# Attention: reworked schedule of the score-maximum blocks and of the transposed row of maxima, with a second slot for that row in PSUM

A Trainium2 kernel in raw Bass, reviewed for correctness before it was run.

## The reference

~~~python
import jax, jax.numpy as jnp
from jax import lax
import numpy as np
D_MODEL = 1024
BATCH = 1
SEQ = 1024
DEPTH = 2
GRID_W = 64
CTX_LEN = 256
Q_BLOCK = 128
ROPE_BASE = 10000.0
RMS_EPS = 1e-6
LN_EPS = 1e-5
MLA_HEADS = 8
MLA_Q_LORA = 384
MLA_KV_LORA = 256
MLA_NOPE = 64
MLA_ROPE = 32
MLA_V = 64
MLA_QK = MLA_NOPE + MLA_ROPE
MLA_SCALE = MLA_QK ** -0.5
HEAD_DIM = 64
GQA_HEADS = 8
GQA_KV_HEADS = 2
GQA_GROUP = GQA_HEADS // GQA_KV_HEADS
GQA_SCALE = HEAD_DIM ** -0.5
MIX_WIDTH = MLA_HEADS * MLA_V + GQA_HEADS * HEAD_DIM
IN_SPLITS = (MLA_Q_LORA,
             MLA_Q_LORA + MLA_KV_LORA,
             MLA_Q_LORA + MLA_KV_LORA + MLA_ROPE,
             MLA_Q_LORA + MLA_KV_LORA + MLA_ROPE + GQA_HEADS * HEAD_DIM,
             MLA_Q_LORA + MLA_KV_LORA + MLA_ROPE + (GQA_HEADS + GQA_KV_HEADS) * HEAD_DIM)
IN_COLS = MLA_Q_LORA + MLA_KV_LORA + MLA_ROPE + (GQA_HEADS + 2 * GQA_KV_HEADS) * HEAD_DIM
N_GROUPS = 4
EXPERTS_PER_GROUP = 8
N_EXPERTS = N_GROUPS * EXPERTS_PER_GROUP
TOP_K = 2
D_FF_EXPERT = 512
MOE_BLOCK = 128
ALPHA = (2.0 * DEPTH) ** 0.25
BETA = (8.0 * DEPTH) ** -0.25
kernel_name = "hybrid_mla_gqa_hmoe_diffusion_block"
def rms_norm(x, g):
    xf = x.astype(jnp.float32)
    y = xf * lax.rsqrt(jnp.mean(jnp.square(xf), axis=-1, keepdims=True) + RMS_EPS)
    return (y * g).astype(x.dtype)
def layer_norm(x, g, b):
    xf = x.astype(jnp.float32)
    mu = jnp.mean(xf, axis=-1, keepdims=True)
    var = jnp.mean(jnp.square(xf - mu), axis=-1, keepdims=True)
    return ((xf - mu) * lax.rsqrt(var + LN_EPS) * g + b).astype(x.dtype)
def modulate(x, shift, scale):
    return x * (1 + scale) + shift
def rope_1d(x, ang):
    d2 = ang.shape[-1]
    cos = jnp.cos(ang)[:, None, :]
    sin = jnp.sin(ang)[:, None, :]
    xf = x.astype(jnp.float32)
    x1, x2 = xf[..., :d2], xf[..., d2:]
    return jnp.concatenate([x1 * cos - x2 * sin, x2 * cos + x1 * sin], axis=-1).astype(x.dtype)
def rope_2d(x, row, col):
    half = x.shape[-1] // 2
    inv = ROPE_BASE ** (-(jnp.arange(0, half, 2, dtype=jnp.float32) / half))
    return jnp.concatenate([rope_1d(x[..., :half], row[:, None] * inv),
                            rope_1d(x[..., half:], col[:, None] * inv)], axis=-1)
def blocked_attention(q, k, v, scale):
    B, L, Hk, G, Dq = q.shape
    nb = L // Q_BLOCK
    qb = jnp.moveaxis(q.reshape(B, nb, Q_BLOCK, Hk, G, Dq), 1, 0)
    def one_block(qblk):
        s = jnp.einsum('bqhgd,bkhd->bhgqk', qblk, k, preferred_element_type=jnp.float32) * scale
        p = jax.nn.softmax(s, axis=-1)
        return jnp.einsum('bhgqk,bkhd->bqhgd', p.astype(v.dtype), v)
    o = lax.map(one_block, qb)
    return jnp.moveaxis(o, 0, 1).reshape(B, L, Hk * G * v.shape[-1])
def mixer_inputs(h, p_attn, row, col):
    w_in, g_q_a, w_q_b, g_kv_a, w_kv_b, g_gq, g_gk = p_attn
    B, L, _ = h.shape
    z = h @ w_in
    q_a, kv_a, k_rope, gq, gk, gv = jnp.split(z, IN_SPLITS, axis=-1)
    q = (rms_norm(q_a, g_q_a) @ w_q_b).reshape(B, L, MLA_HEADS, MLA_QK)
    q_nope, q_rope = q[..., :MLA_NOPE], q[..., MLA_NOPE:]
    kv = (rms_norm(kv_a, g_kv_a) @ w_kv_b).reshape(B, L, MLA_HEADS, MLA_NOPE + MLA_V)
    k_nope, v_mla = kv[..., :MLA_NOPE], kv[..., MLA_NOPE:]
    k_rope = k_rope.reshape(B, L, 1, MLA_ROPE)
    gq = rms_norm(gq.reshape(B, L, GQA_HEADS, HEAD_DIM), g_gq)
    gk = rms_norm(gk.reshape(B, L, GQA_KV_HEADS, HEAD_DIM), g_gk)
    gv = gv.reshape(B, L, GQA_KV_HEADS, HEAD_DIM)
    if row is not None:
        q_rope = rope_2d(q_rope, row, col)
        k_rope = rope_2d(k_rope, row, col)
        gq = rope_2d(gq, row, col)
        gk = rope_2d(gk, row, col)
    q_mla = jnp.concatenate([q_nope, q_rope], axis=-1)[:, :, :, None, :]
    k_mla = jnp.concatenate([k_nope, jnp.broadcast_to(k_rope, (B, L, MLA_HEADS, MLA_ROPE))], axis=-1)
    q_gqa = gq.reshape(B, L, GQA_KV_HEADS, GQA_GROUP, HEAD_DIM)
    return q_mla, k_mla, v_mla, q_gqa, gk, gv
def moe_ffn(h, w_grp, b_grp, w_exp, b_exp, w_gate, w_up, w_down):
    T, D = h.shape
    lg = (h @ w_grp + b_grp).astype(jnp.float32)
    pg = jax.nn.softmax(lg, axis=-1)
    g_star = jnp.argmax(lg, axis=-1)
    p_star = jnp.take_along_axis(pg, g_star[:, None], axis=-1)
    le = (h @ w_exp + b_exp).astype(jnp.float32).reshape(T, N_GROUPS, EXPERTS_PER_GROUP)
    le_g = jnp.take_along_axis(le, g_star[:, None, None], axis=1)[:, 0]
    top_v, top_i = lax.top_k(le_g, TOP_K)
    weights = (p_star * jax.nn.softmax(top_v, axis=-1)).astype(h.dtype)
    expert_id = g_star[:, None] * EXPERTS_PER_GROUP + top_i
    A = T * TOP_K
    flat_e = expert_id.reshape(A)
    order = jnp.argsort(flat_e)
    sorted_e = flat_e[order]
    counts = jnp.bincount(flat_e, length=N_EXPERTS)
    padded = (counts + MOE_BLOCK - 1) // MOE_BLOCK * MOE_BLOCK
    pad_end = jnp.cumsum(padded)
    pad_start = pad_end - padded
    start = jnp.cumsum(counts) - counts
    dest_sorted = pad_start[sorted_e] + jnp.arange(A) - start[sorted_e]
    n_blocks = -(-A // MOE_BLOCK) + N_EXPERTS
    slot_tok = jnp.zeros((n_blocks * MOE_BLOCK,), jnp.int32).at[dest_sorted].set(order // TOP_K)
    block_e = jnp.minimum(jnp.searchsorted(pad_end, jnp.arange(n_blocks) * MOE_BLOCK, side='right'),
                          N_EXPERTS - 1)
    xb = h[slot_tok].reshape(n_blocks, MOE_BLOCK, D)
    def expert_block(args):
        xblk, e = args
        return (jax.nn.silu(xblk @ w_gate[e]) * (xblk @ w_up[e])) @ w_down[e]
    yb = lax.map(expert_block, (xb, block_e)).reshape(n_blocks * MOE_BLOCK, D)
    dest = jnp.zeros((A,), jnp.int32).at[order].set(dest_sorted)
    y = yb[dest].reshape(T, TOP_K, D)
    return jnp.einsum('tk,tkd->td', weights, y)
def setup_inputs(seed: int = 0) -> dict:
    key = jax.random.key(seed)
    ks = jax.random.split(key, 26)
    f32 = jnp.float32
    L, D = DEPTH, D_MODEL
    def nrm(k, shape, scale):
        return jax.random.normal(k, shape, f32) * scale
    return {
        "x": nrm(ks[0], (BATCH, SEQ, D), 1.0),
        "c": nrm(ks[1], (BATCH, D), 1.0),
        "ctx": nrm(ks[2], (BATCH, CTX_LEN, D), 1.0),
        "c_ctx": nrm(ks[3], (D,), 1.0),
        "w_ada": nrm(ks[4], (L, D, 6 * D), D ** -0.5),
        "b_ada": nrm(ks[5], (L, 6 * D), 0.02),
        "w_in": nrm(ks[6], (L, D, IN_COLS), D ** -0.5),
        "g_q_a": 1.0 + nrm(ks[7], (L, MLA_Q_LORA), 0.02),
        "w_q_b": nrm(ks[8], (L, MLA_Q_LORA, MLA_HEADS * MLA_QK), MLA_Q_LORA ** -0.5),
        "g_kv_a": 1.0 + nrm(ks[9], (L, MLA_KV_LORA), 0.02),
        "w_kv_b": nrm(ks[10], (L, MLA_KV_LORA, MLA_HEADS * (MLA_NOPE + MLA_V)), MLA_KV_LORA ** -0.5),
        "g_gqa_q": 1.0 + nrm(ks[11], (L, HEAD_DIM), 0.02),
        "g_gqa_k": 1.0 + nrm(ks[12], (L, HEAD_DIM), 0.02),
        "w_o": nrm(ks[13], (L, MIX_WIDTH, D), MIX_WIDTH ** -0.5 * BETA),
        "ln1_g": 1.0 + nrm(ks[14], (L, D), 0.02),
        "ln1_b": nrm(ks[15], (L, D), 0.02),
        "w_router_grp": nrm(ks[16], (L, D, N_GROUPS), D ** -0.5),
        "b_router_grp": nrm(ks[17], (L, N_GROUPS), 0.01),
        "w_router_exp": nrm(ks[18], (L, D, N_EXPERTS), D ** -0.5),
        "b_router_exp": nrm(ks[19], (L, N_EXPERTS), 0.01),
        "w_gate": nrm(ks[20], (L, N_EXPERTS, D, D_FF_EXPERT), D ** -0.5),
        "w_up": nrm(ks[21], (L, N_EXPERTS, D, D_FF_EXPERT), D ** -0.5),
        "w_down": nrm(ks[22], (L, N_EXPERTS, D_FF_EXPERT, D), D_FF_EXPERT ** -0.5 * BETA),
        "ln2_g": 1.0 + nrm(ks[23], (L, D), 0.02),
        "ln2_b": nrm(ks[24], (L, D), 0.02),
    }
def reference(x, c, ctx, c_ctx, w_ada, b_ada, w_in, g_q_a, w_q_b, g_kv_a, w_kv_b, g_gqa_q, g_gqa_k,
              w_o, ln1_g, ln1_b, w_router_grp, b_router_grp, w_router_exp, b_router_exp,
              w_gate, w_up, w_down, ln2_g, ln2_b):
    B, S, D = x.shape
    C = ctx.shape[1]
    rows = S // GRID_W
    row = jnp.repeat(jnp.arange(rows, dtype=jnp.float32), GRID_W)
    col = jnp.tile(jnp.arange(GRID_W, dtype=jnp.float32), rows)
    silu_c = jax.nn.silu(c)
    silu_cc = jax.nn.silu(c_ctx)
    xc = ctx
    for l in range(DEPTH):
        last = l == DEPTH - 1
        sh_a, sc_a, ga, sh_f, sc_f, gf = jnp.split((silu_c @ w_ada[l] + b_ada[l])[:, None, :], 6, axis=-1)
        csh_a, csc_a, cga, csh_f, csc_f, cgf = jnp.split(silu_cc @ w_ada[l] + b_ada[l], 6, axis=-1)
        p_attn = (w_in[l], g_q_a[l], w_q_b[l], g_kv_a[l], w_kv_b[l], g_gqa_q[l], g_gqa_k[l])
        qm, km, vm, qg, kg, vg = mixer_inputs(modulate(x, sh_a, sc_a), p_attn, row, col)
        qmc, kmc, vmc, qgc, kgc, vgc = mixer_inputs(modulate(xc, csh_a, csc_a), p_attn, None, None)
        o = jnp.concatenate([
            blocked_attention(qm, jnp.concatenate([kmc, km], axis=1),
                              jnp.concatenate([vmc, vm], axis=1), MLA_SCALE),
            blocked_attention(qg, jnp.concatenate([kgc, kg], axis=1),
                              jnp.concatenate([vgc, vg], axis=1), GQA_SCALE)], axis=-1)
        x = layer_norm(ALPHA * x + ga * (o @ w_o[l]), ln1_g[l], ln1_b[l])
        if not last:
            oc = jnp.concatenate([blocked_attention(qmc, kmc, vmc, MLA_SCALE),
                                  blocked_attention(qgc, kgc, vgc, GQA_SCALE)], axis=-1)
            xc = layer_norm(ALPHA * xc + cga * (oc @ w_o[l]), ln1_g[l], ln1_b[l])
        p_moe = (w_router_grp[l], b_router_grp[l], w_router_exp[l], b_router_exp[l],
                 w_gate[l], w_up[l], w_down[l])
        h = modulate(x, sh_f, sc_f).reshape(B * S, D)
        if last:
            y = moe_ffn(h, *p_moe).reshape(B, S, D)
        else:
            hc = modulate(xc, csh_f, csc_f).reshape(B * C, D)
            y_all = moe_ffn(jnp.concatenate([h, hc], axis=0), *p_moe)
            y = y_all[:B * S].reshape(B, S, D)
            xc = layer_norm(ALPHA * xc + cgf * y_all[B * S:].reshape(B, C, D), ln2_g[l], ln2_b[l])
        x = layer_norm(ALPHA * x + gf * y, ln2_g[l], ln2_b[l])
    return x
_drawn_inputs = setup_inputs
def setup_inputs(seed=0):
    import zlib
    import numpy as np
    out = dict(_drawn_inputs(seed))
    spreads = {}
    factors = {'ctx': 4.284,
     'g_q_a': 8.0,
     'g_kv_a': 8.0,
     'g_gqa_q': 8.0,
     'g_gqa_k': 8.0,
     'b_router_grp': 8.0,
     'b_router_exp': 6.266}
    for name, (base, spread) in spreads.items():
        noise = np.random.default_rng([zlib.crc32(name.encode()), seed]).standard_normal(out[name].shape)
        drawn = base * np.exp(spread * noise) if base else spread * noise
        out[name] = __import__('jax').numpy.asarray(drawn.astype(out[name].dtype))
    for name, factor in factors.items():
        out[name] = (out[name] * factor).astype(out[name].dtype)
    return out
~~~

## The kernel before

This version passed the check below.

Parts that the change does not touch are left out, as marked.

~~~python
import numpy as np
import concourse.bass as bass
from concourse import mybir
from contextlib import ExitStack, contextmanager
F32 = mybir.dt.float32
I32 = mybir.dt.int32
F32R = mybir.dt.float32r
ALU = mybir.AluOpType
ACT = mybir.ActivationFunctionType
AX = mybir.AxisListType
P = 128
D = 1024
SEQ = 1024
CTX = 256
DEPTH = 2
KC = D // P
CT = CTX // P
LT = SEQ // P
NT = CT + LT
GRID_W = 64
ROPE_BASE = 10000.0
RMS_EPS = 1e-6
LN_EPS = 1e-5
H_MLA, QLORA, KVLORA, NOPE, ROPE, VD = 8, 384, 256, 64, 32, 64
QK = NOPE + ROPE
MLA_SCALE = QK ** -0.5
H_GQA, H_KV, HD = 8, 2, 64
GQA_SCALE = HD ** -0.5
HEADS = H_MLA + H_GQA
Z_KR = QLORA + KVLORA
Z_G = Z_KR + ROPE
G_ALL = H_GQA + H_KV
Z_V = Z_G + G_ALL * HD
Z_ALL = Z_V + H_KV * HD
NGRP, PER, NE, TOPK, FF = 4, 8, 32, 2, 512
ALPHA = (2.0 * DEPTH) ** 0.25
BIG = 1.0e30
def n_blocks(tiles):
    return (tiles * P * TOPK + NE * (P - 1)) // P
AD_N, AD_Q, AD_K, AD_BUF = 1024, 256, 2, 4
AD_STEPS = DEPTH * 6 * D // AD_N
NS_FIRST, NS_LATER = 4, 6
NS_EARLY = 4
DEAL = (0, 4, 1, 5, 2, 6, 3, 7)
def split_chunks(ns):
    return sorted(DEAL[KC - ns:])
NB = n_blocks(NT)
NJ = NB + NB % 2 + 2
FAR = 1 << 20
ROUND = 1.5 * P * 2.0 ** 23
LIFT = 2048
PK, PIECES = 4, 6
class Early:
    def __init__(self, nc, cx, layer):
        self.nc, self.cx, self.layer = nc, cx, layer
        self.raw_full = [[nc.alloc_semaphore(f"ex_raw_full{u}{p}{layer}") for p in range(PIECES)] for u in range(2)]
        self.first_full = [[nc.alloc_semaphore(f"ex_first_full{u}{p}{layer}") for p in range(PIECES)] for u in range(2)]
        self.x_loaded = [nc.alloc_semaphore(f"ex_x_loaded{u}{layer}") for u in range(2)]
# ... lines 59 to 63 left out
        self.w_loaded = [nc.alloc_semaphore(f"mr_w_loaded{p}{layer}") for p in range(4)]
        self.next_loaded = nc.alloc_semaphore(f"ex_next_loaded{layer}")
# ... lines 66 to 69 left out
    def right(self, name, shape):
        return self.cx.enter_context(self.nc.sbuf_tensor(f"ex_{name}{self.layer}", shape, F32, side="right"))
# ... lines 72 to 105 left out
def keep_busy(nc, C, bank, times, cols=4):
    for _ in range(times):
        nc.tensor.matmul(bank[:, 0:cols * P], C["ident"][:, :], C["ident"][:, :].unsqueeze(1).to_broadcast([P, cols, P]), start=True, stop=True)
@contextmanager
def semaphores(nc, taken=()):
    got = list(taken)
    def new(name, start=1):
        got.append(nc.alloc_semaphore(name))
# ... lines 114 to 119 left out
def projections(nc, A, S, C, R, layer):
    last_layer = layer == DEPTH - 1
    first_layer = layer == 0
    ZW = Z_ALL // 3
    NS = NS_FIRST if first_layer else NS_LATER
    PLAIN = DEAL[:KC - NS]
    SPLIT = split_chunks(NS)
    HERE = 0 if first_layer else NS_EARLY
    N0 = sum(k < 4 for k in SPLIT)
    ORDER = PLAIN + tuple(SPLIT)
    with ExitStack() as cx:
        new_semaphore = cx.enter_context(semaphores(nc, () if first_layer else (R["next_loaded"],)))
        def sb(name, shape, dt=F32):
            return cx.enter_context(nc.sbuf_tensor(f"{name}{layer}", shape, dt))
        def sem(name, start=1):
            return new_semaphore(f"{name}{layer}", start)
        NQ, NKV = H_MLA * QK, H_MLA * (NOPE + VD)
        w_raw = cx.enter_context(nc.sbuf_tensor(f"w_raw{layer}", [P, NS, Z_ALL], F32, side="right"))
        w_lo = nc.alloc_sbuf_tensor_at(f"w_lo{layer}", [P, NS, Z_ALL], F32R, offset=nc.sbuf_top)
        up_raw = cx.enter_context(nc.sbuf_tensor(f"up_raw{layer}", [P, 3 * NQ + 2 * NKV], F32, side="right"))
        up_lo = nc.alloc_sbuf_tensor_at(f"up_lo{layer}", [P, 3 * NQ + 2 * NKV], F32R, offset=nc.sbuf_top)
        hS = cx.enter_context(nc.sbuf_tensor(f"hS{layer}", [P, NS, P], F32, side="right"))
# ... lines 142 to 166 left out
        T = [sb(f"T{g}_", [P, 2, 4, P], F32R) for g in range(4)]
# ... lines 168 to 170 left out
        tp = [cx.enter_context(nc.psum_tensor(f"tp{b}_{layer}", [P, 4, P], F32)) for b in range(2)]
        zp = cx.enter_context(nc.psum_tensor(f"zp{layer}", [P, 3, 512], F32))
        up = cx.enter_context(nc.psum_tensor(f"up{layer}", [P, 2, 512], F32))
        if first_layer:
# ... lines 175 to 178 left out
            adp = cx.enter_context(nc.psum_tensor(f"adp{layer}", [P, 512], F32))
# ... lines 180 to 210 left out
        PRE, STEPS = 1, 16
        LAST = (0, 2, 1, 3)
        NPREP = 64 if first_layer else 32
# ... lines 214 to 219 left out
        def ad_piece(step, q):
            at = step * AD_N
            w = A["w_ada"][at // (6 * D)].rearrange("(p a) n -> p a n", a=KC)
            return w[:, q * AD_K:(q + 1) * AD_K, at % (6 * D):at % (6 * D) + AD_N]
        @block.sync
        def _(sp):
# ... lines 226 to 350 left out
        def _(act):
# ... lines 352 to 368 left out
            def modulate(t):
# ... lines 370 to 374 left out
                for k in range(4):
                    dst = hP[:, PLAIN.index(k), :] if k in PLAIN else hS[:, SPLIT.index(k), :]
                    nc.scalar.activation(dst, turned_x(k), ACT.Identity,
                                         bias=modt[:, bass.ds(t, 1), 0, k:k + 1].rearrange("p a b -> p (a b)"),
# ... lines 379 to 409 left out
            def take_up(t):
# ... lines 411 to 422 left out
                for n in range(2):
                    nc.scalar.activation(v[:, 4 * n * VD:(4 * n + 4) * VD].rearrange("p (h d) -> p h d", h=4),
                                         kv[n][:, :, NOPE:NOPE + VD], ACT.Copy).then_inc(up_v, 1)
            def take_heads(t, at, order=range(4)):
                for i in at:
                    act.wait_ge(q_stored[order[i]], 16 * t + 1)
                    act.wait_ge(heads_full, 4 * t + i + 2)
# ... lines 430 to 518 left out
        def _(dve):
# ... lines 520 to 533 left out
            def modulate(t):
# ... lines 535 to 539 left out
                for k in range(4, KC):
                    dst = hP[:, PLAIN.index(k), :] if k in PLAIN else hS[:, SPLIT.index(k), :]
                    nc.vector.tensor_scalar(dst, turned_x(k),
                                            modt[:, bass.ds(t, 1), 1, k:k + 1].rearrange("p a b -> p (a b)"),
# ... lines 544 to 574 left out
            def turn_queries(t):
                dve.wait_ge(up_act, 4 * t + 3)
                turn(r_tok[:, 0:H_MLA + 1, :], H_MLA + 1, ROPE // 4, rope_mla)
            def take_heads(t, at, order=range(4)):
                for i in at:
                    dve.wait_ge(hi_done, 4 * t + i + 2)
                    g = order[i]
# ... lines 582 to 707 left out
        def _(pe):
            ident = C["ident"]
            def part_x(t, free):
                pe.wait_ge(x_ready, t + 2)
                for b in range(2):
                    free(b)
                    for k in range(4):
                        ins = nc.tensor.transpose(tp[b][:, k, :], xt[:, bass.ts(4 * b + k, P)], ident[:, :])
                    ins.then_inc(x_full, 1)
            def part_z(t, n, k, w_wait=False):
# ... lines 718 to 723 left out
                if k in PLAIN:
                    i = PLAIN.index(k)
                    if n == 0:
                        if k < 4:
# ... lines 728 to 733 left out
                else:
                    i = SPLIT.index(k)
                    if n == 0:
                        pe.wait_ge(hl, 2 * t + k // 4 + 2)
# ... lines 738 to 744 left out
            def part_qa(t):
                pe.wait_ge(qa_ready, t + 2)
                for b, ks in enumerate(((0, 1, 2), (3, 4))):
                    if not (isinstance(t, int) and t == 0):
                        pe.wait_ge(up_v, 2 * t + b)
                    for n, k in enumerate(ks):
                        ins = nc.tensor.transpose(up[:, b, n * P:(n + 1) * P], qa[:, k, :], ident[:, :])
                    ins.then_inc(qa_full, 1)
            def triple(out, ks, cols):
# ... lines 754 to 758 left out
            def part_up(t):
                HW = 4 * QK
# ... lines 761 to 766 left out
            def part_heads(t, tail=False, between=None, order=range(4)):
# ... lines 768 to 771 left out
                for i, g in enumerate(order):
# ... lines 773 to 778 left out
                    for j, src in enumerate(jobs[g]):
                        ins = nc.tensor.transpose(tp[i % 2][:, j, :], src.rearrange("p h d -> p (h d)"), ident[:, :])
                    ins.then_inc(heads_full, 1)
                    if between:
# ... lines 783 to 794 left out
            if first_layer:
# ... lines 796 to 799 left out
                for n in range(2):
                    for m in range(2):
                        ins = nc.tensor.transpose(tp[0][:, 2 * n + m, :], ad_row[:, n, m * P:(m + 1) * P], ident[:, :])
                ins.then_inc(mod_turned, 1)
                pe.wait_ge(mod_taken, 2)
# ... lines 805 to 851 left out
            part_heads(NT - 1, tail=True, order=LAST)
def attention(nc, A, S, C, R, kept, layer):
    G0 = H_MLA // 2
    first_layer = layer < DEPTH - 1
    U = []
    for pair in range(HEADS // 2):
        if first_layer and pair % 2:
            U.append((pair - 1, 0, 2 * CT, CT))
        for half in range(2):
            U.append((pair, CT + half * LT // 2, LT // 2, NT))
    LATENT = [u for u in range(len(U)) if U[u][3] == NT]
    AT = [sum(unit[3] for unit in U[:u]) for u in range(len(U) + 1)]
    PT, QR, RC = 8, 5, 32
    QB = P // 4
    SC = [(0, 512), (512, 1024), (1024, 1280)]
    def place(u):
        return U[u] + (U[u][2] * P,)
    def ahead(u, k):
        if U[u][3] != NT:
            return []
        n = LATENT.index(u)
        if k < 6 and n + 1 < len(LATENT):
            return [(LATENT[n + 1], k + 2)]
        if k >= 8 and n + 2 < len(LATENT):
            return [(LATENT[n + 2], k - 8)]
        return []
    def context_ahead(u, k):
        if U[u][3] == NT and k in (6, 7) and u + 2 < len(U) and U[u + 2][3] == CT:
            return [(u + 2, k - 6)]
        return []
    def blocks(v):
        return 2 if U[v][3] == CT else 2 * U[v][2]
    def turned(u, k):
        if U[u][3] != NT:
            return []
        n = LATENT.index(u)
        if k == 6 and n + 1 < len(LATENT):
            return ([u + 1] if U[u + 1][3] == CT else []) + [LATENT[n + 1]]
        return []
    early = [0]
    begun = [(v, s) for v in early for s in range(blocks(v))] + [(LATENT[1], s) for s in range(2)]
    T_BEFORE = {(v, s): early.index(v) for v in early for s in range(blocks(v))}
    T_BEFORE.update({(LATENT[1], s): len(early) for s in range(2)})
    turns = list(early)
    BEGUN_BEFORE = {v: sum(blocks(w) for w in early[:early.index(v) + 1]) for v in early}
    for u in range(len(U)):
        for k in range(U[u][3]):
            turns += turned(u, k)
            BEGUN_BEFORE.update({v: len(begun) for v in turned(u, k)})
            begun += ahead(u, k) + context_ahead(u, k)
            T_BEFORE.update({vs: len(turns) for vs in ahead(u, k) + context_ahead(u, k)})
    A_NO = {vs: n for n, vs in enumerate(begun)}
    T_NO = {v: n for n, v in enumerate(turns)}
    assert len(A_NO) == len(begun) == sum(blocks(v) for v in range(len(U))) and len(T_NO) == len(U)
    def rows_set(u):
        return 16 * sum(2 * U[w][2] for w in range(u % QR, u + 1, QR))
    def inverted(u, k):
        if U[u][3] != NT or u == 0:
# ... lines 910 to 917 left out
    PRO = A_NO[LATENT[1], 1] + 1
    with ExitStack() as cx:
        new_semaphore = cx.enter_context(semaphores(nc))
        def sb(n, shape, dt=F32):
            return cx.enter_context(nc.sbuf_tensor(f"at_{n}{layer}", shape, dt))
        def sem(n):
            return new_semaphore(f"at_{n}{layer}", 0)
# ... lines 925 to 936 left out
        ot = sb("ot", [P, 2, 4, P])
        nm = sb("nm", [P, 3, 8])
        nmT = sb("nmT", [8, 2, P], F32R)
        st = cx.enter_context(nc.psum_tensor(f"at_st{layer}", [P, 2, 2, 512], F32))
        sc = cx.enter_context(nc.psum_tensor(f"at_sc{layer}", [P, 1536], F32))
        op = cx.enter_context(nc.psum_tensor(f"at_op{layer}", [P, 512], F32))
# ... lines 943 to 945 left out
        kl_clear = sem("kl_clear")
        a_full, max_done, nm_full, nm_out = sem("a_full"), sem("max_done"), sem("nm_full"), sem("nm_out")
        v_done, acc_done, op_taken = sem("v_done"), sem("acc_done"), sem("op_taken")
        den_kept, dc_loaded, r_kept, r_spread = sem("den_kept"), sem("dc_loaded"), sem("r_kept"), sem("r_spread")
        r_full, den_taken, inv_done, ot_ready, o_stored = sem("r_full"), sem("den_taken"), sem("inv_done"), sem("ot_ready"), [sem(f"o_stored{s}") for s in range(2)]
        block = cx.enter_context(nc.Block())
        def score_bank(n):
            return st[:, :, :, :].rearrange("p b h n -> p (b h n)") if n < PRO and n % 2 else sc
        def sums_done(u):
            return sum(unit[3] - 1 for unit in U[:u + 1])
        def q_there(u, x):
            return 16 * sum((2 if U[w][0] < G0 or x == 0 else 1) * (U[w][3] // NT or 2) for w in range(u % QR, u + 1, QR))
        def stored(u):
            return 16 * sum(U[w][3] // NT or 2 for w in range(u % 2, u, 2))
        def load_q(eng, u, x, part):
            first_pair, t0, na, kb, nq = place(u)
            s, per = u % QR, 2 if kb == CT else 1
            tokens = slice(t0 * P, (t0 + na // per) * P)
            if first_pair >= G0 and x == 1 and part == 0:
                return
            for j in range(per):
                pair, at = first_pair + j, slice(j * na // per, (j + 1) * na // per)
                if pair < G0 and part == 0:
                    src, dst = S["heads1"][:, x, pair, tokens], q[0:NOPE, s, x]
                elif pair < G0:
                    row = 2 * ROPE * (pair % 2)
                    src, dst = S["heads2"][row:row + 2 * ROPE, x, pair // 2, tokens], q[NOPE:QK, s, x]
                else:
                    src, dst = S["heads3"][:, part * (1 - x), pair - G0, tokens], q[part * HD:(part + 1) * HD, s, x]
                eng.dma_start(dst[:, :, at, :].rearrange("p h a n -> p h (a n)").bitcast(F32),
                              src.rearrange("(h d) n -> d h n", h=2)).then_inc(q_loaded[s][x], 16)
        def load_k(eng, pair, x, part):
# ... lines 978 to 982 left out
        def set_row(eng, v, heads):
            pair, t0, na, kb, nq = place(v)
            at, x = (QK, 0) if pair < G0 else (0, 1)
            eng.wait_ge(nm_out, T_NO[v] + 1)
            for h in heads:
                for a in range(na):
                    eng.dma_start(q[at:at + 1, v % QR, x, h, a, :].bitcast(F32),
                                  nmT[2 * a + h:2 * a + h + 1, T_NO[v] % 2, :].bitcast(F32)).then_inc(row_set[v % QR], 16)
        @block.sync
        def _(sp):
            def store(u):
                pair, t0, na, kb, nq = place(u)
                per = 2 if kb == CT else 1
                sp.wait_ge(ot_ready, u + 1)
                for j in range(per):
                    sp.dma_start(S["o_s"][t0:t0 + na // per, :, pair + j, :].rearrange("a p n -> p a n"),
                                 ot[:, u % 2, j * na // per:(j + 1) * na // per, :]).then_inc(o_stored[u % 2], 16)
            load_q(sp, 0, 0, 0)
            load_k(sp, 0, 0, 0)
# ... lines 1002 to 1016 left out
            for u in range(len(U)):
# ... lines 1018 to 1020 left out
                if u + 4 < len(U):
                    for x in range(2):
                        for part in range(2):
                            load_q(sp, u + 4, x, part)
                if pair >= G0 and U[u - 1][0] != pair:
                    part = slice((pair - G0) * KC // 4, (pair - G0 + 1) * KC // 4)
                    sp.dma_start(kept.front[:, :, :, :].rearrange("p a b n -> p (a b n)").rearrange("p (k n) -> p k n", k=KC)[:, part, :],
                                 A["w_o"][layer].rearrange("(a p) n -> p a n", p=P)[:, part, :]).then_inc(kept.w_loaded[pair - G0], 16)
                if pair and U[u - 1][0] != pair and pair + 1 < G0:
                    for x in range(2):
                        for part in range(2):
# ... lines 1032 to 1041 left out
            for s in range(2):
                sp.wait_ge(o_stored[s], stored(len(U) + (s - len(U)) % 2))
        @block.tensor
        def _(pe):
            def begin(v, s):
                pair, t0, na, kb, nq = place(v)
                a, h, n = s // 2, s % 2, A_NO[v, s]
                if kb == CT:
                    pair += s
                if s == 0 or kb == CT:
                    pe.wait_ge(q_loaded[v % QR][0], q_there(v, 0))
                    if pair < G0:
                        pe.wait_ge(k_loaded[pair % 2][0], 32 * (pair // 2 + 1))
                    else:
                        pe.wait_ge(g_loaded[0], 32)
                        pe.wait_ge(q_loaded[v % QR][1], q_there(v, 1))
                if n >= PRO:
                    pe.wait_ge(max_done, n)
                elif n >= 2:
                    pe.wait_ge(max_done, n - 1)
                bank = score_bank(n)
                if T_BEFORE[v, s]:
                    pe.wait_ge(nm_out, T_BEFORE[v, s])
                def parts(a, h):
                    if pair < G0:
                        return q[0:QK, v % QR, 0, h, a, :], km[0:QK, pair % 2, 0, h, :]
                    return q[:, v % QR, 0, h, a, :], kg[:, (pair - G0) // 2, :]
                if kb == CT:
                    for n in range(4):
                        qq, kk = parts(2 * s + n // 2, n % 2)
                        ins = nc.tensor.matmul(bank[:, n * kb * P:(n + 1) * kb * P], qq, kk[:, 0:kb * P], start=True, stop=True)
                elif pair >= G0:
                    for row, x, (lo, hi) in ((0, 0, SC[0]), (HD, 1, SC[1]), (0, 0, SC[2])):
                        ins = nc.tensor.matmul(bank[:, lo:hi], q[row:row + HD, v % QR, x, h, a, :],
                                               kg[row:row + HD, (pair - G0) // 2, lo:hi], start=True, stop=True)
                else:
                    qq, kk = parts(a, h)
                    for lo, hi in SC:
                        ins = nc.tensor.matmul(bank[:, lo:hi], qq, kk[:, lo:hi], start=True, stop=True)
                ins.then_inc(a_full, 1)
            def turn(v):
                na = U[v][2]
                pe.wait_ge(max_done, BEGUN_BEFORE[v])
                if T_NO[v]:
                    pe.wait_ge(nm_out, T_NO[v])
                nc.tensor.transpose(sc[0:2 * na, 1280:1408], nm[:, v % 3, 0:2 * na], C["ident"][:, :]).then_inc(nm_full, 1)
            def scores(u, k):
                pair, t0, na, kb, nq = place(u)
                s, j = u % QR, AT[u] + k
                if k == 0:
                    pe.wait_ge(row_set[s], rows_set(u))
                    pe.wait_ge(q_loaded[s][1], q_there(u, 1))
                    if pair < G0:
                        for p in (pair, pair + 1) if kb == CT else (pair,):
                            pe.wait_ge(k_loaded[p % 2][1], 32 * (p // 2 + 1))
                    else:
                        pe.wait_ge(g_loaded[1], 16)
                if j >= 2:
                    pe.wait_ge(exp_done, j - 1)
                else:
                    pe.wait_ge(max_done, PRO)
                keys = slice(k * P, (k + 1) * P)
                for h in range(2):
                    for p, cols, tiles in ((pair, slice(0, nq), slice(0, na)),) if kb == NT or pair >= G0 else \
                            ((pair, slice(0, nq // 2), slice(0, na // 2)), (pair + 1, slice(nq // 2, nq), slice(na // 2, na))):
                        if pair < G0:
                            K = km[:, p % 2, :, h, keys]
                            passes = [(K[0:QK + 1, 0], q[0:QK + 1, s, 0, h, tiles, :]), (K[0:QK, 0], q[0:QK, s, 1, h, tiles, :]),
                                      (K[0:QK, 1], q[0:QK, s, 0, h, tiles, :])]
                        else:
                            kv = (pair - G0) // 2
                            passes = [(kg[:, kv, keys], q[:, s, 0, h, tiles, :]), (kl[:, kv, keys], q[:, s, 1, h, tiles, :])]
                        for m, (kk, qq) in enumerate(passes):
                            ins = nc.tensor.matmul(st[:, j % 2, h, cols], kk, qq, start=(m == 0), stop=(m == len(passes) - 1))
                ins.then_inc(s_full, 1)
            def context_values(u):
                pair, t0, na, kb, nq = place(u)
                pe.wait_ge(den_taken, u)
                pe.wait_ge(exp_done, AT[u] + kb)
                for p, cols in ((pair, slice(0, nq // 2)), (pair + 1, slice(nq // 2, nq))):
                    for k in range(kb):
                        for h in range(2):
                            col = 2 * p + h if pair < G0 else H_MLA + (pair - G0) // 2
                            ins = nc.tensor.matmul(op[VD * h:VD * h + VD, cols], va[:, k, col * VD:(col + 1) * VD],
                                                   pt[:, (AT[u] + k) % PT, h, cols], start=(k == 0), stop=(k == kb - 1))
                ins.then_inc(v_done, kb)
            def values(u, k):
                pair, t0, na, kb, nq = place(u)
                j = AT[u] + k
                if j == 0:
# ... lines 1132 to 1135 left out
                for h in range(2):
                    col = 2 * pair + h if pair < G0 else H_MLA + (pair - G0) // 2
                    ins = nc.tensor.matmul(op[VD * h:VD * h + VD, 0:nq], va[:, k, col * VD:(col + 1) * VD],
                                           pt[:, j % PT, h, 0:nq], start=(k == 0), stop=(k == kb - 1))
                ins.then_inc(v_done, 1)
            def sums(u):
# ... lines 1142 to 1156 left out
            for s in range(2):
                begin(LATENT[1], s)
            pe.wait_ge(ones_set, 3)
            for u in range(len(U)):
# ... lines 1161 to 1183 left out
        def _(act):
# ... lines 1185 to 1189 left out
                    act.wait_ge(v_done, j - PT + 1)
                    w = max(i for i in range(len(U)) if AT[i] <= j - PT)
                    act.wait_ge(acc_done, sums_done(w - 1) + max(j - PT - AT[w], 1))
                nc.scalar.activation(pt[:, j % PT, :, 0:nq], st[:, j % 2, :, 0:nq], ACT.Exp).then_inc(exp_done, 1)
            def take_values(u):
                nq = U[u][2] * P
                act.wait_ge(v_done, AT[u + 1])
                if u > 1:
                    act.wait_ge(ot_ready, u - 1)
                nc.scalar.activation(raw[:, u % 2, 0:nq], op[:, 0:nq], ACT.Copy).then_inc(op_taken, 1)
            def take_sums(u):
                nq = U[u][2] * P
                act.wait_ge(r_full, u + 1)
                n = nq if u == len(U) - 1 else nq // 2
                nc.scalar.activation(den[:, u % 2, 0:n], op[:, 0:n], ACT.Copy).then_inc(den_taken, 1)
            def take_row(v):
                na, n = U[v][2], T_NO[v]
                act.wait_ge(nm_full, n + 1)
                if n >= 2:
                    w = turns[n - 2]
                    act.wait_ge(row_set[w % QR], rows_set(w))
                nc.scalar.activation(nmT[0:2 * na, n % 2, :], sc[0:2 * na, 1280:1408], ACT.Copy).then_inc(nm_out, 1)
            load_q(act, 0, 0, 1)
            load_k(act, 0, 0, 1)
            ones = C["ones"][:, 0:1]
            for s in range(2):
                if s == 1:
                    load_k(act, 0, 1, 1)
                    load_q(act, 0, 1, 1)
                    load_q(act, 1, 0, 1)
                nc.scalar.activation(km[QK:QK + 1, s, 0].rearrange("p h n -> p (h n)"),
                                     ones[QK:QK + 1, :].to_broadcast([1, 2 * NT * P]), ACT.Copy).then_inc(ones_set, 1)
            act.wait_ge(kl_clear, 1)
            nc.scalar.activation(kl[0:1, :, :].rearrange("p h n -> p (h n)"),
                                 ones[0:1, :].to_broadcast([1, H_KV * NT * P]), ACT.Copy).then_inc(ones_set, 1)
            for v in early:
                take_row(v)
                set_row(act, v, (1,))
            for u, x in ((1, 1), (2, 0), (2, 1)):
                load_q(act, u, x, 1)
            for u in range(len(U)):
                for k in range(U[u][3]):
                    exponential(u, k)
# ... lines 1233 to 1240 left out
        def _(dve):
            def maximum(v, s):
                kb, bank = U[v][3], score_bank(A_NO[v, s])
                dve.wait_ge(a_full, A_NO[v, s] + 1)
                if kb == CT:
                    nc.vector.tensor_reduce(nm[:, v % 3, 4 * s:4 * s + 4], bank[:, 0:4 * kb * P].rearrange("p (n k) -> p n k", n=4),
                                            AX.X, ALU.max, negate=True).then_inc(max_done, 1)
                else:
                    nc.vector.tensor_reduce(nm[:, v % 3, s:s + 1], bank[:, 0:kb * P], AX.X, ALU.max, negate=True).then_inc(max_done, 1)
            def accumulate(u, k):
                nq = U[u][2] * P
# ... lines 1252 to 1335 left out
def mix_and_route(nc, A, S, C, T, LG, early, layer):
# ... lines 1337 to 1340 left out
    NR = NGRP + NE
    WP = 4
    PW = KC // WP
    name = f"{layer}"
    with ExitStack() as cx:
        new_semaphore = cx.enter_context(semaphores(nc))
        def sb(n, shape, dt=F32):
            return cx.enter_context(nc.sbuf_tensor(f"mr_{n}_{name}", shape, dt))
        def sem(n):
            return new_semaphore(f"mr_{n}_{name}", 0)
# ... lines 1351 to 1374 left out
        tp = [cx.enter_context(nc.psum_tensor(f"mr_tp{b}_{name}", [P, 4, P], F32)) for b in range(2)]
        mps = [cx.enter_context(nc.psum_tensor(f"mr_mp{b}_{name}", [P, D], F32)) for b in range(2)]
        rp = cx.enter_context(nc.psum_tensor(f"mr_rp_{name}", [P, 512], F32))
        lp = cx.enter_context(nc.psum_tensor(f"mr_lp_{name}", [P, 512], F32))
# ... lines 1379 to 1482 left out
        def _(pe):
# ... lines 1484 to 1494 left out
            def turn(t):
                pe.wait_ge(h_ready, t + 1)
                for b in range(2):
                    if t > 0:
                        pe.wait_ge(t_taken, 2 * t - 1 + b)
                    for k in range(4):
                        ins = nc.tensor.transpose(tp[b][:, k, :], h[:, bass.ts(4 * b + k, P)], C["ident"][:, :])
                    ins.then_inc(t_full, 1)
            def route(t):
# ... lines 1504 to 1506 left out
                for k in range(KC):
                    at = P // 2 * (k % 2)
                    ins = nc.tensor.matmul(rp[at:at + P // 2, 0:P], w_r[:, k, :], hT[:, k, :], start=(k < 2), stop=(k >= KC - 2))
                ins.then_inc(r_full, 1)
            def join(t):
# ... lines 1512 to 1550 left out
        def _(dve):
# ... lines 1552 to 1607 left out
            rest_o(1)
            nc.vector.tensor_tensor(both[:, :], C["ident"][:, 0:NR], C["ident"][:, P // 2:P // 2 + NR], ALU.add).then_inc(both_ready, 1)
            dve.wait_ge(ln_loaded, 32)
            for t in range(n_tiles):
# ... lines 1612 to 1623 left out
def route_and_experts(nc, A, S, C, tables, R, early, layer):
# ... lines 1625 to 1628 left out
    FC = FF // P
    LO0 = 5
    USES, RUN = 5, 6
    FEWEST = TOPK * (NT if layer < DEPTH - 1 else LT)
    with ExitStack() as cx:
        new_semaphore = cx.enter_context(semaphores(nc, early.semaphores()))
        def sb(n, shape, dt=F32):
            return cx.enter_context(nc.sbuf_tensor(f"ex_{n}{layer}", shape, dt))
        def sem(n, start=1):
            return new_semaphore(f"ex_{n}{layer}", start)
# ... lines 1639 to 1653 left out
        tx = cx.enter_context(nc.psum_tensor(f"ex_tx{layer}", [P, KC, P], F32))
        th = cx.enter_context(nc.psum_tensor(f"ex_th{layer}", [P, FC, P], F32))
        gp = cx.enter_context(nc.psum_tensor(f"ex_gp{layer}", [P, FF], F32))
        vp = cx.enter_context(nc.psum_tensor(f"ex_vp{layer}", [P, FF], F32))
        yp = cx.enter_context(nc.psum_tensor(f"ex_yp{layer}", [P, D], F32))
# ... lines 1659 to 1668 left out
        T = tables["tiles"]
# ... lines 1670 to 1677 left out
        E = [room(f"E{k}", [P, nt, NGRP, PER]) for k in range(TOPK)]
# ... lines 1679 to 1693 left out
        pp = cx.enter_context(nc.psum_tensor(f"rt_pp{layer}", [P, 512], F32))
# ... lines 1695 to 1701 left out
        LG = R["lg"][:, t0:NT, :]
# ... lines 1703 to 1800 left out
        def _(pe):
            def turn_x(u, loads):
                pe.wait_ge(x_loaded[u], 16 * loads)
                for c in range(KC):
                    ins = nc.tensor.transpose(tx[:, c, :], xb[:, u, bass.ts(c, P)], C["ident"][:, :])
                ins.then_inc(x_turned, 1)
            def turn_h(b):
                pe.wait_ge(hm_ready, b + 2)
                for c in range(FC):
                    ins = nc.tensor.transpose(th[:, c, :], hm[:, c, :], C["ident"][:, :])
                ins.then_inc(h_turned, 1)
            def product(out, b, u, p0):
# ... lines 1813 to 1857 left out
            def down(b, u, lo):
                for k in range(2):
# ... lines 1860 to 1863 left out
                    W = [w[:, q].rearrange("p a n -> p (a n)").rearrange("p (c n) -> p c n", c=2) for w in (wh, wl)]
# ... lines 1865 to 2004 left out
        def _(dve):
# ... lines 2006 to 2043 left out
            def route():
                ch = Chain(dve, linked)
                V = nc.vector
# ... lines 2047 to 2152 left out
def combine(nc, A, S, C, R, layer, out):
    t0 = CT
    nt = NT - t0
    with ExitStack() as cx:
        new_semaphore = cx.enter_context(semaphores(nc, (R["next_loaded"],)))
        def sb(n, shape):
            return cx.enter_context(nc.sbuf_tensor(f"cb_{n}{layer}", shape, F32))
        def sem(n):
            return new_semaphore(f"cb_{n}{layer}", 0)
# ... lines 2162 to 2165 left out
        ps = [cx.enter_context(nc.psum_tensor(f"cb_ps{b}_{layer}", [P, D], F32)) for b in range(2)]
# ... lines 2167 to 2210 left out
        def _(act):
            for t in range(nt):
# ... lines 2213 to 2216 left out
                if t >= 2:
                    act.wait_ge(centered, t - 1)
                nc.scalar.activation(junk[:, :], u[:, at, :], ACT.Copy, scale=-1.0 / D, accum_out=mean[:, t % 2:t % 2 + 1]).then_inc(mean_done, 1)
                act.wait_ge(mean_done, t + 1)
                if t >= 3:
                    act.wait_ge(scaled, t - 2)
                nc.scalar.activation(c[:, at, :], u[:, at, :], ACT.Identity, bias=mean[:, t % 2:t % 2 + 1]).then_inc(centered, 1)
                act.wait_ge(centered, t + 1)
                if t >= 2:
                    act.wait_ge(eps_done, t - 1)
                nc.scalar.activation(junk[:, :], c[:, at, :], ACT.Square, scale=D ** -0.5, accum_out=var[:, t % 2:t % 2 + 1]).then_inc(var_ready, 1)
        @block.tensor
        def _(pe):
# ... lines 2230 to 2241 left out
        def _(dve):
            for t in range(nt):
                for k in range(TOPK):
                    nc.vector.tensor_scalar(dg[:, t, k, :], C["ident"][:, :], R["wt"][:, k, t:t + 1], None, ALU.mult).then_inc(weights_spread, 1)
            dve.wait_ge(R["rows_loaded"], R["all_rows"])
            def residual(t):
# ... lines 2248 to 2275 left out
CONSTS = ("ident", "tri", "ones", "mhalf", "eps")
TABLES = ("rev", "odd", "half", "step_no", "slot", "slot_up", "slot_last", "place", "row", "lift", "ends")
CONSTS = ("ident", "tri", "ones", "mhalf", "eps")
def backbone(nc, A, consts, out, stop=None):
    S = {}
    def dram(name, shape):
        S[name] = nc.dram_tensor(name, shape, F32, kind="Internal").ap()
# ... lines 2283 to 2292 left out
    with ExitStack() as cx:
        C = {k: cx.enter_context(nc.sbuf_tensor(f"c_{k}", list(consts[k].shape), F32)) for k in CONSTS}
        C["dram"] = consts
        R = {"lg": cx.enter_context(nc.sbuf_tensor("logits", [P, NT, NGRP + NE], F32)),
             "wt": cx.enter_context(nc.sbuf_tensor("weights", [P, TOPK, NT], F32)),
             "src": cx.enter_context(nc.sbuf_tensor("row_from", [P, NJ], I32)),
             "dst": cx.enter_context(nc.sbuf_tensor("row_to", [P, NJ], I32)),
             "wi": cx.enter_context(nc.sbuf_tensor("piece_of", [P, 2, NJ], I32)),
             "mod": cx.enter_context(nc.sbuf_tensor("late_mod", [P, 2, 2, KC], F32)),
             "g_col": cx.enter_context(nc.sbuf_tensor("late_g_col", [P, 5], F32)),
             "tail_stored": cx.enter_context(nc.semaphore("tail_stored")),
             "rows_loaded": cx.enter_context(nc.semaphore("rows_loaded")), "early_rows": 16 * 8, "all_rows": 16 * 10,
             "blk": cx.enter_context(nc.sbuf_tensor("blocks", [P, NJ + 1], I32))}
        loaded = cx.enter_context(nc.semaphore("consts_loaded"))
        tables_loaded = cx.enter_context(nc.semaphore("tables_loaded"))
        with nc.Block() as block:
            @block.sync
            def _(sp):
                for k in CONSTS:
                    n = len(consts[k].shape)
                    at = (slice(None),) * n
                    sp.dma_start(C[k][at], consts[k]).then_inc(loaded, 16)
                sp.wait_ge(loaded, 16 * len(CONSTS))
        lasting = ExitStack()
        for layer in range(DEPTH):
# ... lines 2318 to 2321 left out
            with ExitStack() as lx:
# ... lines 2323 to 2326 left out
                with ExitStack() as tx:
                    tables = {"loaded": tables_loaded, "tiles": {k: tx.enter_context(nc.sbuf_tensor(f"t_{k}{layer}", list(consts[k].shape), F32)) for k in TABLES}}
# ... lines 2329 to 2333 left out
                R["rows"] = lasting.enter_context(nc.sbuf_tensor(f"late_rows{layer}", [P, 2, D], F32))
# ... lines 2335 to 2338 left out
_INS = ["x", "c", "ctx", "c_ctx", "w_ada", "b_ada", "w_in", "g_q_a", "w_q_b", "g_kv_a", "w_kv_b", "g_gqa_q", "g_gqa_k",
# ... lines 2340 to 2379 left out
def kernel(**inputs):
# ... lines 2381 to 2384 left out
    for name in _INS:
        a = np.ascontiguousarray(inputs[name])
        arrays[f"in_{name}"] = a
        A[name] = nc.dram_tensor(f"in_{name}", a.shape, mybir.dt.from_np(a.dtype), kind="ExternalInput").ap()
# ... lines 2389 to 2391 left out
    A["x_turned"] = nc.dram_tensor("in_x_turned", turned.shape, F32, kind="ExternalInput").ap()
    for name, a in constants().items():
        arrays[f"const_{name}"] = a
        consts[name] = nc.dram_tensor(f"const_{name}", a.shape, F32, kind="ExternalInput").ap()
    out = nc.dram_tensor("out_0", (1, SEQ, D), F32, kind="ExternalOutput").ap()
# ... lines 2397 to 2400 left out
~~~

## The change

The change spreads the look-ahead score blocks of the GQA units over steps 0–3, 5 and 6, and moves their turn to step 7. It gives the transposed row of negated maxima two alternating column ranges in `sc`, so that TensorE can transpose the next row before ScalarE has copied the previous one out. Context score blocks no longer wait for that copy, because they write only the first 1024 columns of `sc`. The aim is fewer TensorE stalls around each turn.

~~~diff
--- before.py
+++ after.py
@@ -869,10 +869,11 @@
     def ahead(u, k):
         if U[u][3] != NT:
             return []
         n = LATENT.index(u)
-        if k < 6 and n + 1 < len(LATENT):
-            return [(LATENT[n + 1], k + 2)]
+        steps = (0, 1, 2, 3, 5, 6) if U[u][0] >= G0 else range(6)
+        if k in steps and n + 1 < len(LATENT):
+            return [(LATENT[n + 1], steps.index(k) + 2)]
         if k >= 8 and n + 2 < len(LATENT):
             return [(LATENT[n + 2], k - 8)]
         return []
     def context_ahead(u, k):
@@ -884,9 +885,9 @@
     def turned(u, k):
         if U[u][3] != NT:
             return []
         n = LATENT.index(u)
-        if k == 6 and n + 1 < len(LATENT):
+        if k == (7 if U[u][0] >= G0 else 6) and n + 1 < len(LATENT):
             return ([u + 1] if U[u + 1][3] == CT else []) + [LATENT[n + 1]]
         return []
     early = [0]
     begun = [(v, s) for v in early for s in range(blocks(v))] + [(LATENT[1], s) for s in range(2)]
@@ -1059,9 +1060,9 @@
                     pe.wait_ge(max_done, n)
                 elif n >= 2:
                     pe.wait_ge(max_done, n - 1)
                 bank = score_bank(n)
-                if T_BEFORE[v, s]:
+                if T_BEFORE[v, s] and kb == NT:
                     pe.wait_ge(nm_out, T_BEFORE[v, s])
                 def parts(a, h):
                     if pair < G0:
                         return q[0:QK, v % QR, 0, h, a, :], km[0:QK, pair % 2, 0, h, :]
@@ -1081,11 +1082,12 @@
                 ins.then_inc(a_full, 1)
             def turn(v):
                 na = U[v][2]
                 pe.wait_ge(max_done, BEGUN_BEFORE[v])
-                if T_NO[v]:
-                    pe.wait_ge(nm_out, T_NO[v])
-                nc.tensor.transpose(sc[0:2 * na, 1280:1408], nm[:, v % 3, 0:2 * na], C["ident"][:, :]).then_inc(nm_full, 1)
+                if T_NO[v] >= 2:
+                    pe.wait_ge(nm_out, T_NO[v] - 1)
+                at = 1280 + P * (T_NO[v] % 2)
+                nc.tensor.transpose(sc[0:2 * na, at:at + P], nm[:, v % 3, 0:2 * na], C["ident"][:, :]).then_inc(nm_full, 1)
             def scores(u, k):
                 pair, t0, na, kb, nq = place(u)
                 s, j = u % QR, AT[u] + k
                 if k == 0:
@@ -1207,9 +1209,9 @@
                 act.wait_ge(nm_full, n + 1)
                 if n >= 2:
                     w = turns[n - 2]
                     act.wait_ge(row_set[w % QR], rows_set(w))
-                nc.scalar.activation(nmT[0:2 * na, n % 2, :], sc[0:2 * na, 1280:1408], ACT.Copy).then_inc(nm_out, 1)
+                nc.scalar.activation(nmT[0:2 * na, n % 2, :], sc[0:2 * na, 1280 + P * (n % 2):1280 + P * (n % 2) + P], ACT.Copy).then_inc(nm_out, 1)
             load_q(act, 0, 0, 1)
             load_k(act, 0, 0, 1)
             ones = C["ones"][:, 0:1]
             for s in range(2):
~~~

## The check

The check is the build for the chip, then a run in the instruction-level simulator with its race detector on. The run must end, and the outputs must be finite and agree with the reference within bounds. The ways it can end:

A. it passes
B. a data race: two accesses to the same memory (SBUF, PSUM or DRAM) that nothing orders, a PSUM bank conflict among them
C. a semaphore race: a wait that different increments can meet, or an increment or clear that is not ordered with a wait and can change what the wait sees
D. deadlock or hang: instructions wait on each other for ever, whether the build finds the cycle, the simulator stops, or the run times out
E. NaN or inf turns up in an output or on the way
F. wrong values: finite, but they differ from the reference by more than the check allows
G. a read of memory that was never written or still holds another tile's data, or an access out of bounds
H. the build refuses the kernel: no space, an operand or instruction that the hardware rules do not allow, or a check of the builder such as low-precision accumulation
I. the chip stops the program with an error

## The review, before the run

**Schedule tables.** For GQA units `steps = (0, 1, 2, 3, 5, 6)` has six entries, so `steps.index(k) + 2` still yields blocks 2 to 7. With blocks 0 and 1 begun at `k >= 8` one latent unit earlier, each latent unit gets its eight and the `A_NO` assertion holds. The turn at step 7 follows the last block at step 6 and precedes the next look-ahead at step 8. At step 6 of units 10 and 15 both `ahead` and `context_ahead` yield a block. `begin` orders these with `pe.wait_ge(max_done, n)`. Safe if the unseen engine loops iterate over these same functions.

**`nm[:, v % 3]`.** A slot is rewritten only by blocks begun on TensorE after `turn(v-3)`. For example, unit 13 begins at step 8 of unit 10, while unit 10 was turned during unit 9. `maximum` waits on `a_full`, so the order holds.

**`nmT[:, n % 2]`.** `take_row` still waits for `row_set` of `turns[n - 2]`. Safe.

**Context blocks without the `nm_out` wait.** With `kb = 2` the four matmuls cover `n * 256:(n + 1) * 256`, which is columns 0 to 1023. Those are banks 0 and 1 of `sc`. The row lies in columns 1280 to 1535, which is bank 2. Dropping this wait is safe.

**Latent blocks.** They write columns 1024 to 1279 in the row's bank and keep `pe.wait_ge(nm_out, T_BEFORE[v, s])`. In the old version their addresses never overlapped the row at 1280:1408, so that wait served only to protect the bank.

**The two row slots.** This place deserves the least trust. `at = 1280 + P * (T_NO[v] % 2)` gives 1280:1408 or 1408:1536. A bank holds 512 fp32 columns, so both ranges lie in bank 2 (1024 to 1535). Both also use partitions `0:2 * na`, that is 0:8, in quadrant 0. The second slot separates addresses but not banks.

It remains to see whether two turns can come with no copy ordered between them. Single turns are safe, because latent `begin` calls between units wait for every earlier `nm_out`. In the first layer, however, `turned` returns `[u + 1] + [LATENT[n + 1]]` when a context unit follows.

The first-layer list starts 0, 1, CT 2, 3, 4, so at unit 1, step 6 the turns are 2 and 3.
- `T_NO[2] = 2` and `T_NO[3] = 3`.
- Both have `BEGUN_BEFORE` = 10 + 6 + 2 + 2 + 6 = 26, so the `max_done` wait of turn 3 adds nothing after turn 2.
- Turn 3 now waits only for `nm_out >= 2`. The latent blocks of unit 1 already required that, since their `T_BEFORE` is 2. The copy of row 2 is the increment to 3.

TensorE can therefore issue the transpose of row 3 into 1408:1536 directly after that of row 2. The completion of row 2 raises `nm_full` to 3 and releases ScalarE's `nc.scalar.activation(nmT[0:2 * na, n % 2, :], sc[...])` on 1280:1408. That read and the TensorE write hit the same bank and quadrant, and no semaphore orders them. The old `pe.wait_ge(nm_out, T_NO[v])` did order them. The same pair occurs at units 6, 11 and 16.

The Trainium skill's page "PSUM — Partial Sum Buffer" says that two engines on one bank and quadrant collide even at disjoint columns, and that guarding must be by bank. Layer 1 has no context units and does not show the pair.

**Semaphores.** `nm_full` and `nm_out` each have one incrementing engine, and thresholds match the counts. TensorE may run two turns ahead without ambiguity.

**Deadlock.** A turn depends on reductions of earlier steps, as before. The `nm_out` waits only became weaker.

**Numerics and bounds.** 1280 + 256 = 1536 is the exact width of `sc`. Values and pass order are unchanged, and each transpose is fully written before it is read.

The remaining doubt is whether the detector works on PSUM by bank or only by bytes. The old bank-only wait suggests that banks count.

A 0.19, B 0.73, C 0.01, D 0.03, E 0.005, F 0.015, G 0.01, H 0.005, I 0.005

Forecast: B

## The result

The version failed with a data race.

~~~text
PsumBankConflict: PSUM bank conflict (core 0): Activation READ(at_sc0) and the earlier PE WRITE(at_sc0) both use PSUM bank 6, partitions 0-31, and nothing orders them: the earlier instruction is PE instruction #1598 and engine Activation is only synchronized with PE instructions through #1597. Two engines may not access one 2048-byte PSUM bank within the same 32-partition quadrant at the same time, reads included and whether or not their bytes overlap (here partitions 0-7 on PE and 0-7 on Activation): the bank is one single-ported RAM per partition and the hardware does not arbitrate. On trn2 the NEFF runs to completion and NRT reports TRAINIUM_NC_ERROR_TYPE_PSUM_COLLISION (NRT_EXEC_COMPLETED_WITH_ERR, code 1004), a colliding read can return corrupted data and a colliding Activation or DVE write is mostly dropped; measured for every pairing of a PE write, an Activation read or write and a DVE read or write in one block, clean across quadrants and across banks. Order the two with a semaphore wait, or put them on different banks. (neuron-cc's scheduler fences such pairs, in a pass concourse does not run; Tile serializes the accesses to each PSUM bank.)
Prior Instruction I-2666 :  PE Matmult wait:S[at_nm_out0]>=2 out=[dt.float32@at_sc0_set+1408:[[1536, 8], [1, 128]]] in=[dt.float32@c_ident_set:[[128, 128], [1, 128]], dt.float32@at_nm0_set:[[24, 128], [1, 8]]] start_tensor_calc=True stop_tensor_calc=True is_transpose=True tile_size=(128, 32) tile_position=(0, 0)  update:S[at_nm_full0]++1
Current Instruction I-4968 : ACT Activation wait:S[at_row_set00]>=128 out=[dt.float32r@at_nmT0_set:[[256, 8], [1, 128]]] in=[dt.float32@at_sc0_set+1280:[[1536, 8], [1, 128]], 0, 1, 0] func=ActivationFunctionType.Copy  update:S[at_nm_out0]++1
~~~

## The repair

A later version passed the same check. Against the failing version:

~~~diff
--- before.py
+++ after.py
@@ -1077,22 +1077,21 @@
                                                kg[row:row + HD, (pair - G0) // 2, lo:hi], start=True, stop=True)
                 else:
                     qq, kk = parts(a, h)
                     for lo, hi in SC:
                         ins = nc.tensor.matmul(bank[:, lo:hi], qq, kk[:, lo:hi], start=True, stop=True)
                 ins.then_inc(a_full, 1)
             def turn(v):
                 na = U[v][2]
                 pe.wait_ge(max_done, BEGUN_BEFORE[v])
-                if T_NO[v] >= 2:
-                    pe.wait_ge(nm_out, T_NO[v] - 1)
-                at = 1280 + P * (T_NO[v] % 2)
-                nc.tensor.transpose(sc[0:2 * na, at:at + P], nm[:, v % 3, 0:2 * na], C["ident"][:, :]).then_inc(nm_full, 1)
+                if T_NO[v]:
+                    pe.wait_ge(nm_out, T_NO[v])
+                nc.tensor.transpose(sc[0:2 * na, 1280:1408], nm[:, v % 3, 0:2 * na], C["ident"][:, :]).then_inc(nm_full, 1)
             def scores(u, k):
                 pair, t0, na, kb, nq = place(u)
                 s, j = u % QR, AT[u] + k
                 if k == 0:
                     pe.wait_ge(row_set[s], rows_set(u))
                     pe.wait_ge(q_loaded[s][1], q_there(u, 1))
                     if pair < G0:
                         for p in (pair, pair + 1) if kb == CT else (pair,):
                             pe.wait_ge(k_loaded[p % 2][1], 32 * (p // 2 + 1))
@@ -1204,19 +1203,19 @@
                 act.wait_ge(r_full, u + 1)
                 n = nq if u == len(U) - 1 else nq // 2
                 nc.scalar.activation(den[:, u % 2, 0:n], op[:, 0:n], ACT.Copy).then_inc(den_taken, 1)
             def take_row(v):
                 na, n = U[v][2], T_NO[v]
                 act.wait_ge(nm_full, n + 1)
                 if n >= 2:
                     w = turns[n - 2]
                     act.wait_ge(row_set[w % QR], rows_set(w))
-                nc.scalar.activation(nmT[0:2 * na, n % 2, :], sc[0:2 * na, 1280 + P * (n % 2):1280 + P * (n % 2) + P], ACT.Copy).then_inc(nm_out, 1)
+                nc.scalar.activation(nmT[0:2 * na, n % 2, :], sc[0:2 * na, 1280:1408], ACT.Copy).then_inc(nm_out, 1)
             load_q(act, 0, 0, 1)
             load_k(act, 0, 0, 1)
             ones = C["ones"][:, 0:1]
             for s in range(2):
                 if s == 1:
                     load_k(act, 0, 1, 1)
                     load_q(act, 0, 1, 1)
                     load_q(act, 1, 0, 1)
                 nc.scalar.activation(km[QK:QK + 1, s, 0].rearrange("p h n -> p (h n)"),
~~~

## Which parts matter

Each of these was run through the same check:

- only the part of the repair at lines 1086 to 1089 (from `if T_NO[v] >= 2:`) of the failing version: read memory that it had not written, or went out of bounds ("RuntimeError: Attempt to read data for psum tensor at_sc0 (id: 7) accessed memory that's potentially conflicting with /   - up0 (line 173, ")
- only the part of the repair at lines 1213 to 1213 (from `nc.scalar.activation(nmT[0:2 * na, n % 2, :], sc[0:2 * na, 1280 + P * `) of the failing version: produced NaN or inf ("NonfiniteError: dt.float32@at_st0_set:[[2048, 128], [1, 1024]]_acted has 2 nonfinite elements, 0.00152587890625%")

## Why

The fault is the new pair of row slots in `sc` together with the weaker wait in `turn`. The lines are `if T_NO[v] >= 2:`, `pe.wait_ge(nm_out, T_NO[v] - 1)` and `at = 1280 + P * (T_NO[v] % 2)`.

A PSUM bank holds 512 fp32 columns. The two slots, 1280:1408 and 1408:1536, both lie in the third bank of `sc`, columns 1024 to 1535. Both rows use partitions 0 to 7, so they share quadrant 0 as well. `st` takes four banks before `sc`, so this is bank 6, as the tool says. The slots keep addresses apart, not banks.

The tool's two instructions can be identified:
- The PE instruction writes `at_sc0_set+1408` and waits on `at_nm_out0` for 2. `T_NO[v] - 1 = 2` makes it turn number 3.
- The Activation reads offset 1280, so `n` is even. Its wait is `row_set00` at 128. With `w = turns[0] = 0`, `rows_set(0)` is 16 * 2 * 4 = 128, so `n - 2 = 0` and this is the copy of row 2.

These two rows are turned together. In layer 0 the units begin 0, 1, context unit 2, latent 3. At unit 1, step 6, `turned` returns `[2, 3]`, and `turns` already holds 0 and 1.

Turn 2 needs `nm_out >= 1` and turn 3 needs `nm_out >= 2`. Row 1's copy meets both. Row 2's copy would be the third increment, and nothing on TensorE waits for it there. Both turns also have the same `BEGUN_BEFORE` of 26, so `max_done` gives no delay between them.

Row 2's transpose raises `nm_full` to 3 and releases ScalarE's copy, while TensorE may already be writing row 3. The message says that Activation is ordered only through PE #1597 and that the conflicting write is #1598. This fits ScalarE having waited for turn 2 and not for turn 3.

The repair restores `if T_NO[v]:` and `pe.wait_ge(nm_out, T_NO[v])`. Turn 3 then needs `nm_out >= 3`, so row 2's copy must finish before row 3 is written. That orders the two accesses, so it cures the fault and does not merely silence the checker.

The restored address `1280:1408` in `turn` and in `take_row` is the matching half: writer and reader must name the same columns.

The partial runs show this dependence:
- With only `turn` restored, odd rows are written to 1280:1408 but read from 1408:1536, which nothing in the attention lines shown writes. The run refused a read of `at_sc0` bytes tied to the earlier tensor `up0`.
- With only `take_row` restored, odd rows are written to 1408:1536 but read from 1280:1408, where an even row lies. Wrong maxima reach the scores, and the run stopped on two nonfinite elements in the exponential's input or result on `at_st0`.

Neither part passes alone. Neither run isolates the wait, because the first part carries wait and address together. By the code, restoring the wait while keeping both slots should also order the pair. That is not run, and the second slot would then gain nothing.

The `steps` tuple, the GQA turn at step 7 and `kb == NT` in `begin` are not touched by the repair. The passing version keeps them, so they are not part of the fault.

The code gives the same double turn at units 6, 11 and 16. The tool reports one conflict only, so those are counted from the code and not shown by a run.

## On a chip

Yes, it can do harm on a chip when the accesses overlap in time. The skill page "PSUM — Partial Sum Buffer" gives, for two engines on one bank and quadrant even at disjoint columns, a `PSUM_COLLISION` with status 1004 and mostly wrong data for the colliding reader, which here could spoil the row of maxima. No chip run of this kernel is shown.

## The review in hindsight

The review was right. The deciding step was to test the two slots against the bank and not against addresses: "The second slot separates addresses but not banks."

It then asked whether two turns can come with no copy between them, and found the place where `turned` returns a context unit and a latent unit together. Its numbers match the tool's message: turns 2 and 3, an `nm_out` threshold of 2, a write at 1408 against a read at 1280.

It also rightly closed the dropped wait for context blocks, since these write columns 0 to 1023 only. The passing version keeps that change.

The doubt left at the end, whether the detector works by bank or by bytes, was answered by the run: the message speaks of the bank "whether or not their bytes overlap". No real flaw was found in the argument.

## What to carry to other kernels

When a PSUM buffer gets a second slot, compute the bank and the 32-partition quadrant of each slot. Disjoint columns of one bank in the same quadrant are no double buffer across two engines.
When a wait is loosened by one to use the new slot, look for the trip in which the producer runs twice in a row, such as a helper that returns two units at once, because waits placed elsewhere may cover every other trip.
Move the writer's and the reader's slot addresses together: restoring one side alone produced two further, different failures here.
